# A change to a kernel

A Trainium2 kernel in raw Bass. Each change is traced through the code before it is run; then its result is given, and at the end why.

## The inputs

From the reference program:

~~~python
D_MODEL = 1024
BATCH = 1
SEQ = 512
DEPTH = 2
N_HEADS = 16
N_KV_HEADS = 2
HEAD_DIM = 64
GROUP = N_HEADS // N_KV_HEADS
ROT_DIM = HEAD_DIM // 4
ROPE_THETA = 500000.0
WINDOW = 128
BLOCK = 128
CONV_CH = D_MODEL // 2
CONV_WIDTH = 31
D_FF = -(-(8 * D_MODEL) // (3 * 256)) * 256
EPS = 1e-6
Q_W = N_HEADS * HEAD_DIM
KV_W = N_KV_HEADS * HEAD_DIM
IN_W = Q_W + 2 * KV_W + 2 * CONV_CH + 2 * D_MODEL
SPLITS = tuple(int(s) for s in np.cumsum([Q_W, KV_W, KV_W, CONV_CH, CONV_CH, D_MODEL])[:])
DEPTH_2 = 1
EXPAND = 2
D_MIX = EXPAND * D_MODEL
D_SSD = D_MIX // 2
D_SB = D_MIX - D_SSD
N_SSD_HEADS = D_SSD // HEAD_DIM
N_SB_HEADS = D_SB // HEAD_DIM
SSD_GROUPS = 2
SSD_STATE = 128
CONV_WIDTH_2 = 4
D_CONV = D_SSD + 2 * SSD_GROUPS * SSD_STATE
SSD_CHUNK = 128
SB_BLOCK = 128
D_FF_2 = -(-8 * D_MODEL // (3 * 256)) * 256
N_MOD = 6
IN_SPLITS = [int(s) for s in np.cumsum([D_SSD, D_CONV, N_SSD_HEADS, D_SB, D_SB])]
D_IN_PROJ = IN_SPLITS[-1] + D_SB
def setup_inputs(seed=0):
    out = dict(first_inputs(seed))
    for name, value in second_inputs(seed + 1).items():
        if name != "x":
            out[name + "_2"] = value
    return out
def setup_inputs(seed=0):
    import zlib
    import numpy as np
    out = dict(_drawn_inputs(seed))
    spreads = {}
    factors = {'norm_mix': 4.391,
     'q_norm': 8.0,
     'k_norm': 8.0,
     'sinks': 8.0,
     'conv_b': 2.93,
     'conv_ln_g': 5.027,
     'conv_ln_b': 5.571,
     'norm_ffn': 2.827,
     'b_ada_2': 5.878,
     'norm1_w_2': 8.0,
     'conv_b_2': 64.0,
     'd_skip_2': 200.0,
     'ssd_norm_w_2': 173.07,
     'q_norm_w_2': 80.627,
     'k_norm_w_2': 86.918,
     'norm2_w_2': 22.727}
    for name, (base, spread) in spreads.items():
        noise = np.random.default_rng([zlib.crc32(name.encode()), seed]).standard_normal(out[name].shape)
        drawn = base * np.exp(spread * noise) if base else spread * noise
        out[name] = __import__('jax').numpy.asarray(drawn.astype(out[name].dtype))
    for name, factor in factors.items():
        out[name] = (out[name] * factor).astype(out[name].dtype)
    return out
~~~

## The kernel

This version passes the check below. Parts that the changes do not touch are left out, as marked.

~~~python
import concourse.bass as bass
from concourse import mybir
from contextlib import ExitStack
F32, F32R, BF16, I32 = mybir.dt.float32, mybir.dt.float32r, mybir.dt.bfloat16, mybir.dt.int32
ACT, ALU = mybir.ActivationFunctionType, mybir.AluOpType
AX = mybir.AxisListType
P, T, D = 128, 512, 1024
KT = D // P
BLK = T // P
DEPTH = 2
HD, NH = 64, 16
FT = 22
# ... lines 13 to 15 left out
RW, RR = 4, 2
C_U, C_K, C_Q, C_V, C_GATE, C_CO, C_WO, C_GU, C_DN = 0, 8, 9, 17, 18, 34, 38, 46, 90
C_LAYER = 112
B_DT, B_XBC, B_Z, B_V, B_Q, B_K, B_WO, B_GU, B_DN = 0, 1, 13, 21, 29, 37, 45, 61, 105
C_BLOCK2 = C_LAYER * DEPTH
N_CHUNKS = C_BLOCK2 + 127
def columns(spec):
    at, out = 0, {}
# ... lines 24 to 33 left out
N_PARAMS = LAYER_COLS * DEPTH + MIX_COLS
CONSTS, N_CONSTS = columns([("ident", P), ("ones", P), ("halves", 64), ("later", P), ("keep", P), ("swap", P),
                            ("cos", T), ("sin", T)])
def build(nc, x_t, stream, ada, params, consts, masks, out_t):
    ctx = ExitStack()
    with ctx:
        def sb(name, shape, dt=F32, on=ctx):
            return on.enter_context(nc.sbuf_tensor(name, shape, dt))
        def stage(name):
            return ctx.enter_context(nc.semaphore(name))
# ... lines 44 to 52 left out
        raw = sb("raw", [P, RR, D])
        wh, wl = sb("wh", [P, RW, D], F32R), sb("wl", [P, RW, D], F32R)
        tmp = sb("tmp", [P, 6, T])
        par, cst = sb("par", [P, N_PARAMS]), sb("cst", [P, N_CONSTS])
# ... lines 57 to 60 left out
        mod = sb("mod", [P, 48])
# ... lines 62 to 86 left out
        with ExitStack() as region:
            ah, al = sb("ah", [P, FT * T], F32R, region), sb("al", [P, FT * T], F32R, region)
        with ExitStack() as region:
# ... lines 90 to 100 left out
            sb("under_v2", [P, BLK, D], F32, region)
# ... lines 102 to 107 left out
        with ExitStack() as region:
# ... lines 109 to 112 left out
            v2 = sb("v2", [P, BLK, D], F32, region)
# ... lines 114 to 117 left out
        bank = ctx.enter_context(nc.psum_tensor("bank", [P, 8, T], F32))
# ... lines 119 to 123 left out
        part_at = [slice(SB_FIRST, SB_ALL), slice(0, SB_FIRST)]
        part_cols = [SB_ALL - SB_FIRST, SB_FIRST]
        soft = [tmp_flat[:, 0:SB_ALL], sp1[:, 0:SB_ALL]]
        log1p = [tmp_flat[:, SB_ALL:2 * SB_ALL], ls1[:, :]]
        x_gained = v2[:, :, :].rearrange("p a b -> p (a b)").rearrange("p (a b) -> p a b", b=T)
        part_keys = [(2, 3), (1, 0)]
# ... lines 130 to 136 stand in the diff
        eps_ready = stage("eps_ready")
        consts_ready = stage("consts_ready")
        sq_ready, sq_used = stage("sq_ready"), stage("sq_used")
        root_ready, rstd_ready = stage("root_ready"), stage("rstd_ready")
        hh_ready, hl_ready = stage("hh_ready"), stage("hl_ready")
        x_new = stage("x_new")
# ... lines 143 to 154 left out
        stored = stage("stored")
# ... lines 156 to 177 left out
        down_ready = stage("down_ready")
# ... lines 179 to 184 left out
        def par_l(l, name, j=0, n=1):
            at = l * LAYER_COLS + LAYER_PARAMS[name][0] + j
            return par[:, at:at + n]
# ... lines 188 to 209 left out
        CB, MB, SB, RB = C_BLOCK2, DEPTH * M_LAYER, DEPTH * SQ_LAYER, ROOTS * DEPTH
# ... lines 211 to 213 left out
        XN = 16 * DEPTH
# ... lines 215 to 238 left out
        HEAD_BANK = [4 + j % 4 if j < 12 else 4 + j % 2 for j in range(16)]
        HEAD_FREE = {j: j - 3 if j < 14 else j - 1 for j in range(4, 16)} | {12: 9, 13: 10}
        SSD_BANK = {1: 7}
        MG2 = MB + M_OUT
# ... lines 243 to 248 stand in the diff
        norm1_gained = xg[:, :, :].rearrange("p a b -> p (a b)").rearrange("p (a b) -> p a b", b=T)
        norm1_root = [bank[:, 5, half_cols[0]], bank[:, 7, half_cols[1]]]
        norm1_sum = [bank[:, 4, half_cols[0]], bank[:, 6, half_cols[1]]]
        RSTD_AT = END_AT + BLK * NH
        norm1_shift = [bank[:, (MB + 2 + u % 2) % 4, half_cols[u // 2]] for u in range(4)]
# ... lines 254 to 256 left out
        def rotary(t, first, n):
            at = slice(R_AT + first, R_AT + first + n)
# ... lines 259 to 265 left out
            return bank[:, b:b + 2, :].rearrange("p a (c w d) -> p (a c) w d", c=2, w=2)[:, :, w, :]
        turned_bank = 5
        def gate_bank(g):
            return 4 if g % 2 else 6
        v_step = v_t[:, :].rearrange("p (a b) -> p a b", a=BLK)
# ... lines 271 to 279 stand in the diff
            first = CONSTS["keep"][0]
            sp.dma_start(cst[:, 0:first], consts[:, 0:first]).then_inc(consts_in, 16)
            sp.dma_start(par[:, KT:], params[:, KT:]).then_inc(params_in, 16)
            sp.dma_start(cst[:, first:], consts[:, first:]).then_inc(tables_in, 16)
            sp.dma_start(tmp[:, 4:6, :].rearrange("p a t -> p (a t)")[:, 0:5 * P], masks).then_inc(masks_in, 16)
            def refill(c):
                sp.wait_ge(lo_ready, c - RR + 1)
                sp.dma_start(raw[:, c % RR, :], stream[c]).then_inc(raw_in[c % RR], 16)
            def refills(first, end):
                passes = (end - first) // RR
                with sp.Fori(0, passes) as i:
                    for s in range(RR):
                        sp.wait_ge(lo_ready, i * RR + (first + s - RR + 1))
                        sp.dma_start(raw[:, (first + s) % RR, :], stream[bass.ds(i * RR + (first + s), 1)].rearrange("a p n -> p (a n)")).then_inc(raw_in[(first + s) % RR], 16)
                for c in range(first + passes * RR, end):
                    refill(c)
            def take_rows(l, t):
                b, i = R_BATCH[t]
                sp.wait_ge(lin_free, M_LAYER * l + (M_Q[t] if t < KT else M_KSPREAD) + 1)
                if b == 2:
                    sp.wait_ge(rows_back[0], 16 * len(R_TILES[0]) * (l + 1))
                at = i * R_ROWS
                sp.dma_start(rows_of(b, i), rotary(t, 0, R_ROWS)).then_inc(rows_in[b], 16)
                for n in range(4):
                    sp.dma_start(other_rows[b % 2][at + 8 * n:at + 8 * n + 8, :], rotary(t, 8 * (n ^ 1), 8)).then_inc(rows_in[b], 16)
            def rows_home(l, b):
                sp.wait_ge(turned_rows, 3 * l + b + 1)
                for i, t in enumerate(R_TILES[b]):
                    sp.dma_start(rotary(t, 0, R_ROWS), rows_of(b, i)).then_inc(rows_back[b], 16)
            done = 2 * RR
            for l in range(DEPTH):
# ... lines 311 to 319 left out
                        rows_home(l, 0)
                refills(c0 + C_V + ahead, c0 + C_GATE + 2 + ahead)
                rows_home(l, 1)
                refills(c0 + C_GATE + 2 + ahead, c0 + C_GATE + 4 + ahead)
# ... lines 324 to 333 stand in the diff
                pool.wait_ge(hi_ready, c + 1)
                nc.gpsimd.tensor_tensor(wl[:, slot, :], raw[:, raw_slot, :], wh[:, slot, :].bitcast(F32),
                                        ALU.subtract).then_inc(lo_ready, 1)
            def rests(first, end):
# ... lines 338 to 358 left out
            def step_values(l):
                pool.wait_ge(lin_free, M_LAYER * l + M_VT + 2)
                nc.gpsimd.tensor_tensor(v_step[:, 1:BLK, :], v[:, 1:BLK, :], v[:, 0:BLK - 1, :], ALU.subtract).then_inc(v_stepped, 1)
            done = 2
            pool.wait_ge(lo_ready, 2)
# ... lines 364 to 382 left out
            def ssd_rest(t):
                pool.wait_ge(ssdh_ready, t + 1)
                nc.gpsimd.tensor_tensor(sl_[:, t, :], z[:, t, :], sh_[:, t, :].bitcast(F32), ALU.subtract).then_inc(ssdl_ready, 1)
# ... lines 386 to 391 left out
            def square_rest(i):
                item = SB + S_HEADS + i
                pool.wait_ge(sq_ready, item + 1)
                nc.gpsimd.tensor_tensor(square_lo[:, i % 2, :], tmp[:, item % 2, :], square_hi[:, i % 2, :].bitcast(F32), ALU.subtract).then_inc(square_split, 1)
# ... lines 396 to 413 left out
            def soft_rest(t, p, e):
                pool.wait_ge(soft_ready, piece(t, p, e) + 1)
                nc.gpsimd.tensor_tensor(soft_lo[:, e, part_at[p]], soft[e][:, part_at[p]], soft_hi[:, e, part_at[p]].bitcast(F32), ALU.subtract).then_inc(soft_split, 1)
# ... lines 417 to 443 left out
            rests(c, N_CHUNKS)
        @block.scalar
        def _(act):
# ... lines 447 to 452 left out
            n_chunks = N_CHUNKS
            def round_chunk(c, wait_used=True):
                if isinstance(c, int) and c >= n_chunks:
                    return
                return round_slot(c, c % RW, c % RR, 16 * (c // RR + 1), wait_used)
            def round_slot(c, slot, raw_slot, landed, wait_used=True):
                act.wait_ge(raw_in[raw_slot], landed)
                if wait_used:
                    act.wait_ge(used, c - (RW - 1))
                af(wh[:, slot, :], raw[:, raw_slot, :], ACT.Copy).then_inc(hi_ready, 1)
# ... lines 463 to 465 left out
                af(tmp[:, item % 2, :], src, ACT.Square).then_inc(sq_ready, 1)
            def root_of(item, dst, src, mean):
                act.wait_ge(sq_used, item)
                af(dst, src, ACT.Sqrt, bias=eps[0:src.shape[0], :], scale=mean).then_inc(root_ready, 1)
# ... lines 470 to 493 stand in the diff
                mix_square(t)
            root_of_sum(1)
            act.wait_ge(params_in, 16)
            for l in range(DEPTH):
                c0, m0, s0 = l * C_LAYER, l * M_LAYER, l * SQ_LAYER
                if l:
                    for t in range(KT):
                        act.wait_ge(x_new, 16 * l - 8 + t + 1)
                        af(hh[:, t, :], x[:, t, :], ACT.Copy, scale=par_l(l, "norm_mix", t)).then_inc(hh_ready, 1)
                    for t in range(KT):
                        mix_square(t)
                    round_chunk(c0 + RW - 1)
# ... lines 506 to 508 left out
                def products(i):
                    n = PRODUCTS_AT.get(i, 0)
                    for j in range(multiplied[0], multiplied[0] + n):
                        act.wait_ge(glu_ready, CT * l + 2)
                        w = par_l(l, "conv_w", TAPS + j)
                        if j == 0:
                            af(conv[:, 1, :], glu[:, 1, 0:T], ACT.Identity, bias=par_l(l, "conv_b", 1), scale=w).then_inc(tap_ready, 1)
                        else:
                            if j > 4:
                                act.wait_ge(tap_added, N_ADDS * l + j - 4)
                            af(th[:, 0, 4 + (j - 1) % 4, :], glu[:, 1, j:j + T], ACT.Copy, scale=w).then_inc(tap_ready, 1)
# ... lines 520 to 533 left out
                for t in range(KT):
# ... lines 535 to 538 left out
                    af(q[:, t, :], bank[:, M_Q[t] % 4, :], ACT.Copy, scale=par_l(l, "qk_gain", 1 + t)).then_inc(lin_free, 1)
# ... lines 540 to 572 left out
                def merged_hi(m):
                    act.wait_ge(merged, KT * l + m + 1)
                    af(mh[:, m, :], tmp[:, 4 + m % 2, :], ACT.Copy, scale=0.5).then_inc(mh_ready, 1)
# ... lines 576 to 581 left out
                def probs_out(g):
# ... lines 583 to 585 left out
                    af(prob_t[:, g % 2, 0, :, :], bank[:, turned_bank, :].rearrange("p (a b) -> p a b", a=4), ACT.Copy).then_inc(turned_out, 1)
                def attention_out(g):
                    n, j = group(g)
                    act.wait_ge(pv_ready, 16 * l + g + 1)
                    af(q[:, 2 * j:2 * j + 2, n * P:n * P + P],
                       bank[:, 7, 0:2 * P].rearrange("p (a b) -> p a b", a=2), ACT.Copy).then_inc(pv_out, 1)
                for g in range(CO_FROM):
# ... lines 593 to 607 left out
                    if g == LN_HI:
                        for t in range(CT):
                            act.wait_ge(silu_ready, CT * l + t + 1)
                            af(ch[:, t, :], conv[:, t, :], ACT.Copy, scale=0.5).then_inc(ch_ready, 1)
# ... lines 612 to 636 left out
                for t in range(KT):
                    act.wait_ge(used, c0 + C_WO + t + 1)
                    round_chunk(c0 + C_WO + t + RW)
                    act.wait_ge(x_new, 16 * l + t + 1)
                    square(s0 + SQ_FFN + t, x[:, t, :])
                    af(hh[:, t, :], x[:, t, :], ACT.Copy, scale=par_l(l, "norm_ffn", t)).then_inc(hh_ready, 1)
# ... lines 643 to 646 left out
                with act.Fori(0, FT // 2) as i:
                    for p in range(2):
# ... lines 649 to 653 left out
                        af(ah[:, bass.ts(i * 2 + p, T)], tmp[:, 4 + p, :], ACT.Copy).then_inc(ah_ready, 1)
# ... lines 655 to 732 left out
            def y_root(g):
                act.wait_ge(y_summed, g + 1)
                af(bank[:, 4 + g, :], bank[:, 4 + g, :], ACT.Sqrt, bias=eps[:, :], scale=1.0 / (D // 2)).then_inc(root_ready, 1)
            for t in range(KT):
# ... lines 737 to 743 left out
                if t == 0:
                    for g in range(2):
                        act.wait_ge(bn_turned, g + 1)
                        af(bn[:, g, :, :].rearrange("p a b -> p (a b)"), bank[:, 4 + g, :], ACT.Copy).then_inc(bn_out, 1)
            def copy_v(t):
# ... lines 749 to 751 left out
                af(v_tmp[t % 2][:, :], bank[:, V_BANK[t % 2], :], ACT.Copy).then_inc(v2_copied, 1)
# ... lines 753 to 778 left out
            for t in range(KT):
# ... lines 780 to 784 left out
                af(sh_[:, t, :], z[:, t, :], ACT.Copy).then_inc(ssdh_ready, 1)
# ... lines 786 to 796 left out
            def heads_out(t):
                act.wait_ge(o_ready, t + 1)
                af(oh[:, t, :], bank[:, 7, :], ACT.Copy).then_inc(oh_ready, 1)
# ... lines 800 to 831 left out
            def gain_of(t):
                af(x_gained[:, t, :], x[:, t, :], ACT.Copy, scale=mod_gain[:, 1, t:t + 1]).then_inc(gained, 1)
            def last_square(h):
                af(tmp[:, (SB + S_NORM2 + KT - 1) % 2, half_cols[h]], x[:, KT - 1, half_cols[h]], ACT.Square).then_inc(sq_ready, 1)
            def norm2_root_of(h):
                act.wait_ge(sum_ready, N2 + 2 + h)
                af(norm2_root[h], norm2_sum[h], ACT.Sqrt, bias=eps[:, :], scale=1.0 / D).then_inc(root_ready, 1)
            for t in range(KT - 1):
                act.wait_ge(x_new, XN + t + 1)
# ... lines 841 to 847 left out
            for u in range(2 * KT):
                h, t = u // KT, u % KT
                act.wait_ge(xn_ready, 2 * KT + u + 1)
                af(hh[:, t, half_cols[h]], tmp[:, 2 + u % 4, half_cols[h]], ACT.Copy).then_inc(hh_ready, 1)
                if u == 1:
                    act.wait_ge(x_new, XN + KT)
# ... lines 854 to 861 left out
            with act.Fori(0, FT // 2) as i:
                for p in range(2):
# ... lines 864 to 869 left out
                    af(ah[:, bass.ts(i * 2 + p, T)], tmp[:, 4 + p, :], ACT.Copy).then_inc(ah_ready, 1)
            for kk in range(FT):
                round_chunk(CB + B_DN + kk + RW)
        @block.vector
        def _(dve):
            links = [0]
            tt, ts, stt = nc.vector.tensor_tensor, nc.vector.tensor_scalar, nc.vector.scalar_tensor_tensor
# ... lines 877 to 881 left out
            def invert(dst, src):
                roots[0] += 1
                dve.wait_ge(root_ready, roots[0])
                nc.vector.reciprocal(dst, src).then_inc(rstd_ready, 1)
# ... lines 886 to 894 left out
                    tt(root[:, :], root[:, :], tmp[:, (item + t) % 2, :], ALU.add).then_inc(sq_used, 1)
            def modulation_gain(n):
                if n == 0:
                    ts(q_gain[:, :], par_m("q_gain"), HD ** -0.5, None, ALU.mult)
# ... lines 899 to 907 stand in the diff
                    dve.wait_ge(hh_ready, 8 * nu + t + 1)
                    stt(hl[:, t, :], x[:, t, :], gain, hh[:, t, :].bitcast(F32), ALU.mult, ALU.subtract).then_inc(hl_ready, 1)
                def mix_add(t):
                    item = l * SQ_LAYER + SQ_MIX
                    dve.wait_ge(sq_ready, item + t + 1)
                    if t > 1:
# ... lines 914 to 926 stand in the diff
                    for t in range(2, 5):
                        gained_rest(2 * l, t, par_l(l, "norm_mix", t))
                    for t in range(1, 4):
                        mix_add(t)
                    gained_rest(2 * l, 5, par_l(l, "norm_mix", 5))
                    gained_rest(2 * l, 6, par_l(l, "norm_mix", 6))
                    for t in range(4, KT):
                        mix_add(t)
                    gained_rest(2 * l, 7, par_l(l, "norm_mix", 7))
# ... lines 936 to 945 left out
                link(ts(neg_sink[:, :], par_l(l, "sink", 0, NH), -1.0, None, ALU.mult))
                ts(par_l(l, "conv_w", 0, CT * TAPS), par_l(l, "conv_w", 0, CT * TAPS), 0.5, None, ALU.mult)
                link(nc.vector.memset(glu[:, :, 0:TAPS - 1], 0.0))
                dve.wait_ge(sum_ready, 2 * l + 1)
                ts(q_floor[:, :], bank[:, 5, 0:BLK], HD * EPS / D, HD * EPS * EPS, ALU.mult, ALU.add)
# ... lines 951 to 953 left out
                def taps(n):
                    for t, j in own[tapped[0]:tapped[0] + n]:
# ... lines 956 to 960 left out
                        if j == TAPS - 1:
                            ts(conv[:, t, :], acc, par_l(l, "conv_b", t), None, ALU.add).then_inc(conv_ready, 1)
                    tapped[0] += n
                for t in range(CT):
# ... lines 965 to 976 left out
                    stt(glu[:, t, TAPS - 1:], tmp[:, 2 + t % 2, :], 1.0, tmp[:, 5, :], ALU.add, ALU.mult).then_inc(glu_ready, 1)
# ... lines 978 to 983 left out
                for t in range(KT):
# ... lines 985 to 987 left out
                    if t == 2:
                        dve.wait_ge(k_spread, l + 1)
                        dve.wait_ge(lin_free, m0 + M_KSPREAD)
                        stt(k[:, :], k[:, :], par_l(l, "qk_gain", 0), bank[:, M_KSPREAD % 4, :], ALU.mult, ALU.mult).then_inc(lin_free, 1)
# ... lines 992 to 1009 left out
                def maxima(g):
# ... lines 1011 to 1025 left out
                    tt(pairs_of(sink_arg[:, s, :]), of_heads(par_l(l, "sink", 0, NH)), pairs_of(neg_max[:, s, :]), ALU.add).then_inc(max_ready, 1)
# ... lines 1027 to 1040 left out
                def gate_attention(m):
                    dve.wait_ge(gate_tanh, 16 * l + m + 1)
                    stt(q[:, m, :], th[:, 1, m, :], 1.0, q[:, m, :], ALU.add, ALU.mult).then_inc(gated, 1)
                def scaled_silu(t):
                    dve.wait_ge(conv_tanh, CT * l + t + 1)
                    stt(conv[:, t, :], tmp[:, LN_TMP[t], :], 1.0, conv[:, t, :], ALU.add, ALU.mult).then_inc(silu_ready, 1)
                def out_rest(t):
                    dve.wait_ge(ch_ready, CT * l + t + 1)
                    stt(cl[:, t, :], conv[:, t, :], 0.5, ch[:, t, :].bitcast(F32), ALU.mult, ALU.subtract).then_inc(cl_ready, 1)
                def gate_conv(m, b):
# ... lines 1051 to 1055 left out
                    stt(th[:, 0, m, :], th[:, 0, m, :], 1.0, bank[:, b, :], ALU.add, ALU.mult).then_inc(co_out, 1)
# ... lines 1057 to 1063 left out
                def merged_rest(m):
                    dve.wait_ge(mh_ready, KT * l + m + 1)
                    stt(ml[:, m, :], tmp[:, 4 + m % 2, :], 0.5, mh[:, m, :].bitcast(F32), ALU.mult, ALU.subtract).then_inc(ml_ready, 1)
# ... lines 1067 to 1333 left out
            def run_differences(t):
# ... lines 1335 to 1337 left out
                for e in range(2):
                    h, dst = 2 * t + e, within[t % 2][e]
# ... lines 1340 to 1346 left out
            def normed_y(t):
                stt(z[:, t, :], z[:, t, :], par_m("ssd_norm", t), bank[:, 4 + t // 4, :], ALU.mult, ALU.mult).then_inc(y_normed, 1)
# ... lines 1349 to 1390 left out
            def norm_head(i):
                dst, gain = (q2[:, i, :], q_gain[:, :]) if i < 8 else (k2[:, i - 8, :], par_m("k_gain"))
# ... lines 1393 to 1396 left out
                stt(dst, dst, gain, rstd_of, ALU.mult, ALU.mult).then_inc(qk2_normed, 1)
# ... lines 1398 to 1402 left out
            def add_ssd(t):
                dve.wait_ge(used, CB + B_WO + t + 1)
                stt(x[:, t, :], bank[:, SSD_BANK.get(t, 6), :], mod[:, 16 + t:17 + t], x[:, t, :], ALU.mult, ALU.add).then_inc(ssd_added, 1)
# ... lines 1406 to 1410 left out
            def absolute(t, p, e):
                dve.wait_ge(logit_ready, piece(t, p, e) + 1)
                ts(log1p[e][:, part_at[p]].bitcast(I32), logit[e][p].bitcast(I32), 0x7FFFFFFF, None, ALU.bitwise_and).then_inc(abs_ready, 1)
            def third_softplus(t, e):
                dve.wait_ge(log1p_ready, piece(t, 0, e) + 1)
                at, from_ = slice(SB_AT[3], SB_AT[3] + P), SB_BANK[e][3]
                stt(soft[e][:, at], flat[:, from_:from_ + P], 0.0, log1p[e][:, at], ALU.max, ALU.add).then_inc(third_ready, 1)
            def later_softplus(t, e):
# ... lines 1419 to 1423 left out
                stt(soft[e][:, at], flat[:, from_:from_ + 2 * P], 0.0, log1p[e][:, at], ALU.max, ALU.add).then_inc(soft_ready, 1)
            def first_softplus(t, e):
                dve.wait_ge(second_joined, 2 * t + e + 1)
                stt(soft_hi[:, e, part_at[1]], logit[e][1], 0.0, log1p[e][:, part_at[1]], ALU.max, ALU.add)
                stt(soft[e][:, part_at[1]], logit[e][1], 0.0, log1p[e][:, part_at[1]], ALU.max, ALU.add).then_inc(soft_ready, 1)
            def heads_out(t):
                dve.wait_ge(oh_ready, t + 1)
                tt(ol[:, t, :], bank[:, 7, :], oh[:, t, :].bitcast(F32), ALU.subtract).then_inc(ol_ready, 1)
# ... lines 1432 to 1463 left out
            for t in range(KT - 1):
                dve.wait_ge(used, CB + B_WO + KT + t + 1)
                stt(x[:, t, :], bank[:, t % 4 if t else 6, :], mod[:, 16 + t:17 + t], x[:, t, :], ALU.mult, ALU.add).then_inc(x_new, 1)
# ... lines 1467 to 1470 left out
            def shifted(u):
# ... lines 1472 to 1477 left out
                stt(tmp[:, 2 + u % 4, half_cols[h]], norm2_root[h], mod[:, 24 + t:25 + t], x_gained[:, t, half_cols[h]], ALU.mult, ALU.add).then_inc(xn_ready, 1)
            def shifted_rest(u):
                h, t = u // KT, u % KT
                dve.wait_ge(hh_ready, 8 * N2 + 8 + u + 1)
                tt(hl[:, t, half_cols[h]], tmp[:, 2 + u % 4, half_cols[h]], hh[:, t, half_cols[h]].bitcast(F32), ALU.subtract).then_inc(hl_ready, 1)
# ... lines 1483 to 1490 left out
            last_x(1, 6).then_inc(x_new, 1)
# ... lines 1492 to 1497 left out
            for h in range(2):
                invert(rstd[:, half_cols[h]], norm2_root[h])
            cg, pg = CB + B_GU, DEPTH * FT
            with dve.Fori(0, FT // 2) as i:
                for p in range(2):
# ... lines 1503 to 1505 left out
                    dve.wait_ge(used, i * 4 + (cg + 2 * p + 2))
                    tt(tmp[:, 4 + p, :], bank[:, 2 * p + 1, :], rstd[:, :], ALU.mult).then_inc(lin_free, 1)
                    dve.wait_ge(ffn_silu, i * 2 + (pg + p + 1))
                    dve.wait_ge(lin_free, i * 4 + (MG2 + 2 * p + 2))
# ... lines 1510 to 1521 stand in the diff
            def three(dst, slot, blk, xh, xl, start, stop):
                w = slice(blk * P, blk * P + P)
                mm(dst, wh[:, slot, w], xh, start=start, stop=False)
                mm(dst, wh[:, slot, w], xl, start=False, stop=False)
                return mm(dst, wl[:, slot, w], xh, start=False, stop=stop)
            def tile(c, slot, b, xh, xl, before=lambda kk: None):
                pe.wait_ge(lo_ready, c + 1)
                for kk in range(KT):
                    before(kk)
                    last = three(bank[:, b, :], slot, kk, xh[:, kk, :], xl[:, kk, :], kk == 0, kk == KT - 1)
                last.then_inc(used, 1)
            def sum_squares(item, dst, weights, start, stop):
                pe.wait_ge(sq_ready, item + 1)
                mm(dst, weights, tmp[:, item % 2, :], start=start, stop=stop).then_inc(sq_used, 1)
# ... lines 1536 to 1544 left out
            def two_tiles(c, xh, xl, before):
                for kk in range(6):
                    before(kk)
                    for s in range(2):
                        if kk == 0:
                            pe.wait_ge(lo_ready, c + s + 1)
# ... lines 1551 to 1557 left out
            def shared_tiles(c, banks, before, first=lambda s: None):
                for kk in range(6):
                    before(kk)
                    for s, b in enumerate(banks):
                        if kk == 0:
                            pe.wait_ge(lo_ready, c + s + 1)
# ... lines 1564 to 1571 left out
            for l in range(DEPTH):
                c0, m0, s0 = l * C_LAYER, l * M_LAYER, l * SQ_LAYER
                def lin(c, m, before=lambda kk: None):
                    if m >= 4:
                        pe.wait_ge(lin_free, m0 + m - 3)
                    elif l:
                        pe.wait_ge(x_new, 16 * l - 8 + m + 1)
# ... lines 1579 to 1593 left out
                if l:
                    shared_tiles(c0 + C_U, range(3), inputs_and_sum, lambda s: pe.wait_ge(x_new, 16 * l - 8 + s + 1))
                else:
                    def zeros(n):
                        for _ in range(n):
# ... lines 1599 to 1618 stand in the diff
                    zeros(2).then_inc(zeros_used, 1)
                    hi_hi(1, 0)
                    hi_hi(1, 1)
                    hi_lo(0, 1)
                    hi_lo(1, 0)
                    hi_lo(1, 1)
                    lo_hi(1, 0)
                    lo_hi(1, 1)
                    for kk in range(2, KT):
                        for s in range(2):
                            hi_hi(s, kk)
                            lo_hi(s, kk)
# ... lines 1631 to 1687 left out
                def out(m, b):
                    c = c0 + C_CO + m // 2
                    pe.wait_ge(lo_ready, c + 1)
# ... lines 1691 to 1772 left out
                for m in range(2, KT):
                    if m >= 4:
                        pe.wait_ge(x_new, 16 * l + m - 3)
# ... lines 1776 to 1778 left out
                for s in range(4):
                    pe.wait_ge(x_new, 16 * l + 4 + (M_GU + s) % 4 + 1)
# ... lines 1781 to 1789 left out
                def down(c, slot, at, start, stop, banks_free=None):
                    pe.wait_ge(lo_ready, c + 1)
                    for m in [4, 5, 6, 7, 0, 1, 2, 3] if start else range(KT):
                        if start and m == 0:
                            pe.wait_ge(*banks_free)
                        last = three(bank[:, m, :], slot, m, ah[:, at], al[:, at], start, stop)
                        if stop and m < KT - 1:
                            last.then_inc(down_ready, 1)
                    last.then_inc(used, 1)
                cd = c0 + C_DN
# ... lines 1800 to 1811 left out
            def last_two(m, first, width):
                ends = []
                for kk in (FT - 2, FT - 1):
                    at = slice(kk * T + first, kk * T + first + width)
                    slot, w, dst = (cd + kk) % RW, slice(m * P, m * P + P), bank[:, m, first:first + width]
# ... lines 1817 to 1998 left out
            def ssd_block(n):
                t, kk = n // KT, n % KT
                c = CB + B_WO + t
                if kk == 0:
                    pe.wait_ge(lo_ready, c + 1)
# ... lines 2004 to 2032 left out
            def heads_block(t, kk):
                c = CB + B_WO + KT + t
                if kk == 0:
                    pe.wait_ge(lo_ready, c + 1)
# ... lines 2037 to 2116 left out
            for t in range(2, KT - 1):
                if t >= 5:
                    pe.wait_ge(x_new, XN + t - 3)
                c = CB + B_WO + KT + t
                tile(c, c % RW, t % 4, oh, ol)
            def norm2_squares(h):
# ... lines 2123 to 2126 left out
                mm(norm2_sum[h], ones, tmp[:, (SB + S_NORM2 + KT - 1) % 2, half_cols[h]], start=False, stop=True).then_inc(sum_ready, 1)
            c = CB + B_WO + 2 * KT - 1
            pe.wait_ge(lo_ready, c + 1)
            pe.wait_ge(x_new, XN + KT - 4)
            pe.wait_ge(ssd_added, KT)
            for h, b in enumerate([(KT - 1) % 4, 6]):
                for kk in range(KT):
                    if h == 1 and kk == 4:
                        norm2_squares(0)
                    last = three(bank[:, b, half_cols[h]], c % RW, kk, oh[:, kk, half_cols[h]], ol[:, kk, half_cols[h]], kk == 0, kk == KT - 1)
                last.then_inc(used if h else half_ready, 1)
            cg, pg = CB + B_GU, DEPTH * FT
            for u in range(2 * KT):
# ... lines 2140 to 2143 left out
                for i in range(3):
                    if u == 0:
                        pe.wait_ge(lo_ready, cg + i + 1)
                        pe.wait_ge(x_new, XN + KT - 1)
                    last = three(bank[:, i, half_cols[h]], (cg + i) % RW, kk, hh[:, kk, half_cols[h]], hl[:, kk, half_cols[h]], kk == 0, kk == KT - 1)
                    if u == 2 * KT - 1:
                        last.then_inc(used, 1)
            pe.wait_ge(x_new, XN + KT)
            tile(cg + 3, (cg + 3) % RW, 3, hh, hl)
            with pe.Fori(1, FT // 2) as i:
# ... lines 2154 to 2157 left out
            pe.wait_ge(al_ready, pg + 1)
            cd = CB + B_DN
            down(cd, cd % RW, bass.ts(0, T), True, False, (lin_free, MG2 + 2 * FT))
            pe.wait_ge(al_ready, pg + FT)
# ... lines 2162 to 2168 stand in the diff
    heads = np.arange(NH * HD).reshape(NH, HD)
    pairs = np.stack([heads[:NH // 2], heads[NH // 2:]], axis=1).reshape(-1)
    def tiles(w):
        kt, nt = w.shape[0] // P, w.shape[1] // P
# ... lines 2173 to 2175 left out
    def weave(a, b):
        return np.stack([a, b], axis=1).reshape(-1, P, D)
# ... lines 2178 to 2180 left out
    for l in range(DEPTH):
        w = f["w_in"][l]
        at = np.cumsum([0, NH * HD, P, P, CT * P, CT * P, D, D])
        wq, wk, wv, wu, wug, wga, wgb = (w[:, a:b] for a, b in zip(at[:-1], at[1:]))
        co = tiles(f["w_conv_out"][l][:, pairs]).reshape(4, 2, P, CT * P).transpose(0, 2, 1, 3).reshape(4, P, D)
        gu = f["w_gate_up"][l]
        chunks += [weave(tiles(wug), tiles(wu)), tiles(wk[:, turned]), tiles(wq[:, turned_pairs]), tiles(wv), tiles(wga[:, pairs]), tiles(wgb[:, pairs]),
                   co, tiles(f["w_out"][l][pairs]), weave(tiles(gu[:, :FT * P]), tiles(gu[:, FT * P:])),
                   f["w_down"][l].reshape(FT, P, D)]
        two = lambda g: np.concatenate([g, g])[:, None]
        cols += [col(f["norm_mix"][l]), col(f["norm_ffn"][l]), two(f["k_norm"][l])[turned], np.repeat(two(f["q_norm"][l])[turned], 8, axis=1),
# ... lines 2192 to 2195 left out
    at = np.cumsum([0, D, XT * P, NH, D, D, D])
# ... lines 2197 to 2206 left out
    stream = np.concatenate(chunks)
    par = np.concatenate(cols, axis=1)
# ... lines 2209 to 2229 left out
    for at in range(0, P, 16):
# ... lines 2231 to 2238 left out
    x_t = f["x"][0].T.reshape(KT, P, T).transpose(1, 0, 2)
# ... lines 2240 to 2251 left out
    args.append(nc.dram_tensor("out_t", (P, KT, T), F32, kind="ExternalOutput").ap())
# ... lines 2253 to 2256 left out
~~~

## The check

Each version is built for the chip and then run in the instruction-level simulator with its race detector on. The run must end, and the outputs must be finite and agree with the reference within bounds. A version can fail by a data race, a semaphore race, a deadlock, NaN or inf, wrong values, a read of memory that it has not written, or a refusal by the build. The simulator fills memory that was never written with NaN and refuses most reads of bytes that still belong to an earlier tile.

## Change 1, to the kernel above

~~~diff
--- before.py
+++ after.py
@@ -130,7 +130,9 @@
         logit = [[flat[:, SB_BANK[e][2]:SB_BANK[e][2] + part_cols[0]], flat[:, SB_BANK[e][0]:SB_BANK[e][0] + part_cols[1]]] for e in range(2)]
         norm_in, params_in, consts_in, tables_in, masks_in = (stage(n) for n in ("norm_in", "params_in", "consts_in", "tables_in", "masks_in"))
         zeros_ready, zeros_used = stage("zeros_ready"), stage("zeros_used")
-        x_in = [stage(f"x_in{i}") for i in range(4)]
+        x_in = [stage(f"x_in{i}") for i in range(5)]
+        half_in = [stage(f"half_in{i}") for i in range(2)]
+        half_hi, half_lo, end_half = stage("half_hi"), stage("half_lo"), stage("end_half")
         raw_in = [stage(f"raw_in{i}") for i in range(RR)]
         hi_ready, lo_ready = stage("hi_ready"), stage("lo_ready")
         used = stage("used")
@@ -243,6 +245,9 @@
         END_AT = 2 * BLK * NH
         acc_of = lambda i: bank[:, 4 + i % 3, :]
         half_cols = [slice(0, T // 2), slice(T // 2, T)]
+        chunk_half = [slice(0, D // 2), slice(D // 2, D)]
+        X_TILES = [(0, 1), (1, 2), (2, 4), (4, 6), (6, 8)]
+        X_LOAD = {t: i for i, (a, b) in enumerate(X_TILES) for t in range(a, b)}
         norm2_root = [bank[:, 5, half_cols[0]], bank[:, 6, half_cols[1]]]
         norm2_sum = [bank[:, 4, half_cols[0]], bank[:, 7, half_cols[1]]]
         norm1_squares = [xc[:, i, :] for i in range(KT)]
@@ -271,9 +276,20 @@
         block = ctx.enter_context(nc.Block())
         @block.sync
         def _(sp):
-            sp.dma_start(raw[:, 0, :], stream[0]).then_inc(raw_in[0], 16)
-            sp.dma_start(par[:, 0:KT], params[:, 0:KT]).then_inc(norm_in, 16)
-            sp.dma_start(raw[:, 1, :], stream[1]).then_inc(raw_in[1], 16)
+            def load_half(s, n):
+                at = chunk_half[n]
+                sp.dma_start(raw[:, s, at], stream[s][:, at]).then_inc(raw_in[s] if n else half_in[s], 16)
+            def load_x(i):
+                a, b = X_TILES[i]
+                sp.dma_start(x[:, a:b, :], x_t[:, a:b, :]).then_inc(x_in[i], 16)
+            load_half(0, 0)
+            load_x(1)
+            load_half(1, 0)
+            load_x(2)
+            load_half(0, 1)
+            load_x(3)
+            load_half(1, 1)
+            load_x(4)
             for s in range(RR):
                 sp.wait_ge(lo_ready, s + 1)
                 sp.dma_start(raw[:, s, :], stream[RR + s]).then_inc(raw_in[s], 16)
@@ -324,10 +340,13 @@
                 rows_home(l, 2)
                 done = c0 + C_GATE + 4 + ahead
             refills(done, N_CHUNKS)
-            for t in range(KT):
+            for t in range(KT - 1):
                 sp.wait_ge(x_new, XN + 8 + t + 1)
                 sp.dma_start(out_t[:, t, :], x[:, t, :]).then_inc(stored, 16)
-            sp.wait_ge(stored, 16 * KT)
+            for h in range(2):
+                sp.wait_ge(x_new, XN + 8 + KT + h)
+                sp.dma_start(out_t[:, KT - 1, half_cols[h]], x[:, KT - 1, half_cols[h]]).then_inc(stored, 16)
+            sp.wait_ge(stored, 16 * (KT + 1))
         @block.gpsimd
         def _(pool):
             def rest(c, slot, raw_slot):
@@ -470,24 +489,35 @@
             def root_of_sum(n):
                 act.wait_ge(sum_ready, n)
                 af(root[:, :] if n <= N1 else bank[:, 5, :], bank[:, 4, :], ACT.Sqrt, bias=eps[:, :], scale=1.0 / D).then_inc(root_ready, 1)
-            for j in range(4):
-                act.dma_start(x[:, 2 * j:2 * j + 2, :], x_t[:, 2 * j:2 * j + 2, :]).then_inc(x_in[j], 16)
+            act.dma_start(par[:, 0:KT], params[:, 0:KT]).then_inc(norm_in, 16)
+            act.dma_start(x[:, 0:1, :], x_t[:, 0:1, :]).then_inc(x_in[0], 16)
+            def round_half(s, n):
+                at = chunk_half[n]
+                act.wait_ge(raw_in[s] if n else half_in[s], 16)
+                af(wh[:, s, at], raw[:, s, at], ACT.Copy).then_inc(hi_ready if n else half_hi, 1)
             def first_gained(t):
-                act.wait_ge(x_in[t // 2], 16)
+                act.wait_ge(x_in[X_LOAD[t]], 16)
                 af(hh[:, t, :], x[:, t, :], ACT.Copy, scale=par_l(0, "norm_mix", t)).then_inc(hh_ready, 1)
             def mix_square(t):
                 af(q[:, t, :] if t else bank[:, 4, :], x[:, t, :], ACT.Square).then_inc(sq_ready, 1)
             act.wait_ge(eps_ready, 1)
             link(af(touched[:, :], eps[:, :], ACT.Sqrt))
-            round_chunk(0, False)
+            round_half(0, 0)
             act.wait_ge(norm_in, 16)
             first_gained(0)
             first_gained(1)
-            round_chunk(1, False)
-            for t in range(2, KT):
-                first_gained(t)
+            round_half(1, 0)
+            first_gained(2)
+            first_gained(3)
+            round_half(0, 1)
+            first_gained(4)
+            first_gained(5)
+            round_half(1, 1)
+            first_gained(6)
+            first_gained(7)
+            mix_square(0)
             round_chunk(2, False)
-            for t in range(4):
+            for t in range(1, 4):
                 mix_square(t)
             round_chunk(3, False)
             for t in range(4, KT):
@@ -899,9 +929,10 @@
                 stt(mod_gain[:, n, :], mod[:, 24 * n + 8:24 * n + 16], 1.0, par_m(f"norm{n + 1}", 0, KT), ALU.add, ALU.mult).then_inc(mod_ready, 1)
             nc.vector.memset(eps[:, :], EPS).then_inc(eps_ready, 1)
             nc.vector.memset(win_mask[:, :], 0.0).then_inc(zeros_ready, 1)
-            def first_rest(c):
-                dve.wait_ge(hi_ready, c + 1)
-                tt(wl[:, c, :], raw[:, c, :], wh[:, c, :].bitcast(F32), ALU.subtract).then_inc(lo_ready, 1)
+            def first_rest(c, n):
+                at = chunk_half[n]
+                dve.wait_ge(hi_ready if n else half_hi, c + 1)
+                tt(wl[:, c, at], raw[:, c, at], wh[:, c, at].bitcast(F32), ALU.subtract).then_inc(lo_ready if n else half_lo, 1)
             for l in range(DEPTH):
                 c0, m0 = l * C_LAYER, l * M_LAYER
                 def gained_rest(nu, t, gain):
@@ -914,13 +945,19 @@
                         dve.wait_ge(sq_used, item + t)
                     tt(root[:, :] if t == KT - 1 else bank[:, 4, :], bank[:, 4, :], q[:, t, :], ALU.add).then_inc(sq_used, 1 if t > 1 else 2)
                 if l == 0:
-                    first_rest(0)
+                    first_rest(0, 0)
                     dve.wait_ge(norm_in, 16)
                     gained_rest(0, 0, par_l(0, "norm_mix", 0))
                     gained_rest(0, 1, par_l(0, "norm_mix", 1))
-                    first_rest(1)
-                    for t in range(2, KT):
-                        gained_rest(0, t, par_l(0, "norm_mix", t))
+                    first_rest(1, 0)
+                    gained_rest(0, 2, par_l(0, "norm_mix", 2))
+                    gained_rest(0, 3, par_l(0, "norm_mix", 3))
+                    first_rest(0, 1)
+                    gained_rest(0, 4, par_l(0, "norm_mix", 4))
+                    gained_rest(0, 5, par_l(0, "norm_mix", 5))
+                    first_rest(1, 1)
+                    gained_rest(0, 6, par_l(0, "norm_mix", 6))
+                    gained_rest(0, 7, par_l(0, "norm_mix", 7))
                     for t in range(1, KT):
                         mix_add(t)
                 else:
@@ -1510,12 +1547,16 @@
                     tt(tmp[:, 4 + p, :], tmp[:, 4 + p, :], tmp[:, 2 + p, :], ALU.mult).then_inc(ffn_act, 1)
                     dve.wait_ge(ah_ready, i * 2 + (pg + p + 1))
                     tt(al[:, bass.ts(i * 2 + p, T)], tmp[:, 4 + p, :], ah[:, bass.ts(i * 2 + p, T)].bitcast(F32), ALU.subtract).then_inc(al_ready, 1)
-            for t in range(KT):
-                if t < KT - 1:
-                    dve.wait_ge(down_ready, (KT - 1) * DEPTH + t + 1)
+            for t in range(KT - 1):
+                dve.wait_ge(down_ready, (KT - 1) * DEPTH + t + 1)
+                stt(x[:, t, :], bank[:, t, :], mod[:, 40 + t:41 + t], x[:, t, :], ALU.mult, ALU.add).then_inc(x_new, 1)
+            t = KT - 1
+            for h, at in enumerate(half_cols):
+                if h:
+                    dve.wait_ge(used, N_CHUNKS)
                 else:
-                    dve.wait_ge(used, N_CHUNKS)
-                stt(x[:, t, :], bank[:, t, :], mod[:, 40 + t:41 + t], x[:, t, :], ALU.mult, ALU.add).then_inc(x_new, 1)
+                    dve.wait_ge(end_half, 1)
+                stt(x[:, t, at], bank[:, t, at], mod[:, 40 + t:41 + t], x[:, t, at], ALU.mult, ALU.add).then_inc(x_new, 1)
         @block.tensor
         def _(pe):
             mm = nc.tensor.matmul
@@ -1599,20 +1640,20 @@
                             last = mm(bank[:, 7, :], win_mask[:, 0:P], win_mask[:, :], start=True, stop=True)
                         return last
                     def hi_hi(s, kk):
-                        pe.wait_ge(hi_ready, s + 1)
+                        pe.wait_ge(half_hi if kk < KT // 2 else hi_ready, s + 1)
                         pe.wait_ge(hh_ready, kk + 1)
                         return mm(bank[:, s, :], wh[:, s, kk * P:kk * P + P], hh[:, kk, :], start=kk == 0, stop=False)
                     def lo_hi(s, kk):
-                        pe.wait_ge(lo_ready, s + 1)
+                        pe.wait_ge(half_lo if kk < KT // 2 else lo_ready, s + 1)
                         return mm(bank[:, s, :], wl[:, s, kk * P:kk * P + P], hh[:, kk, :], start=False, stop=False)
                     def hi_lo(s, kk):
                         pe.wait_ge(hl_ready, kk + 1)
                         return mm(bank[:, s, :], wh[:, s, kk * P:kk * P + P], hl[:, kk, :], start=False, stop=kk == KT - 1)
                     pe.wait_ge(zeros_ready, 1)
-                    zeros(20)
+                    zeros(13)
                     hi_hi(0, 0)
+                    lo_hi(0, 0)
                     zeros(1)
-                    lo_hi(0, 0)
                     hi_hi(0, 1)
                     lo_hi(0, 1)
                     hi_lo(0, 0)
@@ -2162,7 +2203,15 @@
             with pe.Fori(0, (FT - 2) // RW) as i:
                 for s in range(RW):
                     down(i * RW + (cd + 1 + s), (cd + 1 + s) % RW, bass.ts(i * RW + (1 + s), T), False, False)
-            down(cd + FT - 1, (cd + FT - 1) % RW, bass.ts(FT - 1, T), False, True)
+            c, at = cd + FT - 1, slice((FT - 1) * T, FT * T)
+            pe.wait_ge(lo_ready, c + 1)
+            for m in range(KT - 1):
+                three(bank[:, m, :], c % RW, m, ah[:, at], al[:, at], False, True).then_inc(down_ready, 1)
+            for h in range(2):
+                at, w, dst = slice((FT - 1) * T + h * T // 2, (FT - 1) * T + (h + 1) * T // 2), slice((KT - 1) * P, D), bank[:, KT - 1, half_cols[h]]
+                mm(dst, wh[:, c % RW, w], ah[:, at], start=False, stop=h > 0, skip_group_check=h > 0)
+                mm(dst, wh[:, c % RW, w], al[:, at], start=False, stop=h > 0, skip_group_check=h > 0)
+                mm(dst, wl[:, c % RW, w], ah[:, at], start=False, stop=True, skip_group_check=h > 0).then_inc(used if h else end_half, 1)
 def arrange(inputs):
     import numpy as np
     f = {name: np.asarray(a) for name, a in inputs.items()}
~~~

### Trace

1. Hunks in order.
 - Semaphores: `x_in` grows from 4 to 5; `half_in[2]`, `half_hi`, `half_lo`, `end_half` are new.
 - Names: `chunk_half`, `X_TILES`, `X_LOAD`.
 - SP start: chunks 0 and 1 load in halves into `raw`; x loads 1 to 4 move to SP.
 - SP end: the last `out_t` tile is stored in two halves.
 - ACT start: it issues the `par[:, 0:KT]` and x tile 0 loads; `round_half`; `mix_square(0)` moves ahead of `round_chunk(2)`.
 - DVE start: `first_rest(c, n)` by halves.
 - DVE end: the last residual add is split in two.
 - PE start: `hi_hi`/`lo_hi` wait on half semaphores; 13 zero matmuls where 20 stood.
 - PE end: the last down chunk is written out, with bank 7 in two column halves.

2. Do the half loads cover what is read? `chunk_half` is columns 0:512 and 512:1024. Blocks kk = 0..3 end at column 512, and `kk < KT // 2` selects kk = 0..3. `load_half(s, 0)` raises `half_in[s]` to 16 and `load_half(s, 1)` raises `raw_in[s]` to 16. `round_half` waits on the one belonging to its half, so each in-flight half has its own semaphore, as the Trainium skill's DMA page asks.

3. Are the chunk counts intact? ACT order is (0,0), (1,0), (0,1), (1,1), so `half_hi` goes 1, 2 and then `hi_ready` goes 1, 2. DVE follows the same order: `half_lo` 1, 2, then `lo_ready` 1, 2. For s = 1, kk = 2 PE waits `half_hi >= 2`; for s = 1, kk = 5 it waits `hi_ready >= 2`. `hi_lo` has no weight wait, but the printed calls follow a `hi_hi` of the same s and kk. The pool still starts at `pool.wait_ge(lo_ready, 2)`, so its increments do not meet the DVE ones. The counts agree.

4. Can SP overwrite `raw[:, 0, :]` too early? The refill waits `lo_ready >= 1`, raised by `first_rest(0, 1)`. That follows `first_rest(0, 0)` on DVE, and ACT's reads of both halves precede the DVE waits. The `raw_in[0]` increment to 32 therefore comes after ACT's wait for 16, and `round_chunk(2)` asks for 32. This closes.

5. Is there a cycle at the start? SP issues all eight loads without waiting. ACT's DMAs precede its waits. `first_gained(0)` needs `x_in[0]`, tile 1 needs `x_in[1]`, tiles 2 and 3 need `x_in[2]`, and so on to `x_in[4]` for tiles 6 and 7. DVE needs `half_hi` 1, `hh_ready` 1 and 2, `half_hi` 2, `hh_ready` 3 and 4, `hi_ready` 1, exactly ACT's production order. ACT's `round_chunk(2, False)` needs the refill, which needs `lo_ready` 1, reached with what ACT has already issued. No cycle appears.

6. Does the moved `mix_square(0)` collide? It writes bank 4. The first printed DVE use of bank 4 is `mix_add(1)`, which waits `sq_ready` for item t = 1, later on ACT. The printed PE zero matmuls write bank 7. x tile 0 is in place by `x_in[0]`. The number of squares is unchanged. Fewer zero matmuls alter only time, and `zeros(2).then_inc(zeros_used, 1)` remains.

7. Final counts. `down_ready` receives 7 increments from m = 0..6, as `if stop and m < KT - 1` gave. `used` still receives one, from h = 1. On DVE `x_new` rises to XN+15 over seven tiles, then XN+16 and XN+17. SP waits `XN + 8 + KT + h`, that is XN+16 and XN+17. Stores are 7 + 2 = 9, and the wait is `16 * (KT + 1)` = 144. These agree.

8. Final slices and accumulation. With FT = 22, h = 0 takes columns 10752:11008 and h = 1 takes 11008:11264, matching `(FT - 1) * T` and `FT * T`. The weight slice is 896:1024. All matmuls have `start=False`, so no `first_mm` clears the bits; each half adds to its own columns of bank 7. h = 0 marks `stop=True` on its third matmul, and h = 1 carries `skip_group_check`. The Trainium skill's PSUM page says `last_mm` has no effect on the bits, so the arithmetic is right. Whether the group check accepts the half-width h = 0 without the skip cannot be read from printed lines.

9. Does DVE touch bank 7 while PE still writes it? PE's h = 0 ends with `.then_inc(used if h else end_half, 1)`, so `end_half` reaches 1 after the third of six matmuls. PE then issues, with no wait, three matmuls into `bank[:, KT - 1, half_cols[1]]`: bank 7, columns 256:512, all 128 partitions. DVE has `dve.wait_ge(end_half, 1)` and then `stt(x[:, t, at], bank[:, t, at], ...)` with t = 7: a read of bank 7, columns 0:256, all partitions. Its only order against PE is with h = 0. The `used >= N_CHUNKS` wait stands only before the second half.

10. Are disjoint columns enough? The Trainium skill's PSUM page says a TensorE write and a VectorE read in the same bank and 32-partition quadrant at once raise a collision, and that disjoint columns of the bank still collide. A bank here is `T` = 512 fp32, exactly 2 KiB, so both halves lie in one bank. In contrast, the existing split at the second norm uses `enumerate([(KT - 1) % 4, 6])`, banks 3 and 6, and `norm2_sum` puts its halves in banks 4 and 7. The final split has no such separation.

11. Could timing hide it? At h = 0's end DVE may still be on tile 6, having been freed by `down_ready` for m = 6 only three half-width matmuls earlier. On such a schedule the read might fall after h = 1. That is chance: no semaphore makes DVE wait, so the two accesses remain unordered. Before the change, the read of bank 7 waited for `used >= N_CHUNKS`, after every write.

12. Remaining ends. SP's store of half 0 of x tile 7 may run beside DVE's write of half 1; these are different SBUF bytes. The SP wait for XN+16 follows the half-0 write. `mod` and `x` operands keep their partitions. Nothing else opens.

13. Weighing. The start-up split closes by its half semaphores, and the end counts agree. The standing fault is bank 7: DVE reading its first half while PE is free to write its second half. A detector that treats PSUM by bank would report it as an unordered bank conflict; one that looks only at bytes or at actual overlap could let it through, and the values would then be right. The forecast is a data race on bank 7 at the last tile.

Verdict before the run: it fails with a data race (chance of passing: 27 in 100).

### Result

The version failed with a data race.

~~~text
PsumBankConflict: PSUM bank conflict (core 0): DVE READ(bank) and the earlier PE WRITE(bank) both use PSUM bank 7, partitions 0-31, and nothing orders them: the earlier instruction is PE instruction #9758 and engine DVE is only synchronized with PE instructions through #9755.
Prior Instruction I-14254 :  PE Matmult out=[dt.float32@bank_set+3840:[[4096, 128], [1, 256]]] in=[dt.float32r@ah_set+11008:[[11264, 128], [1, 256]], dt.float32r@wl_set+2944:[[4096, 128], [1, 128]]] start_tensor_calc=False stop_tensor_calc=True tile_size=(128, 128) tile_position=(0, 0)  update:S[used]++1
Current Instruction I-6871 : DVE TensorScalarPtr wait:S[end_half]>=1 out=[dt.float32@x_set+3584:[[4096, 128], [1, 256]]] in=[dt.float32@bank_set+3584:[[4096, 128], [1, 256]], dt.float32@mod_set+47:[[48, 128], [1, 1]], dt.float32@x_set+3584:[[4096, 128], [1, 256]]] op0=AluOpType.mult reverse0=False op1=AluOpType.add reverse1=False apply_transpose=False is_tensor_scalar_addr=False is_scalar_tensor_tensor=True is_tensor_tensor_scan=False negate_second_output=False  update:S[x_new]++1
~~~

## Trying a fix

Steps 9 and 10 found it: DVE's read after `end_half` is synchronized through PE #9755, while #9758, the h = 1 `wl` matmul, writes bank 7 at +3840. The last chunk's second half needs another bank; bank 0 is free once DVE has added tile 0.

~~~diff
--- before.py
+++ after.py
@@ -345,5 +345,5 @@
                 sp.dma_start(out_t[:, t, :], x[:, t, :]).then_inc(stored, 16)
             for h in range(2):
-                sp.wait_ge(x_new, XN + 8 + KT + h)
+                sp.wait_ge(x_new, XN + 8 + KT + 2 * h)
                 sp.dma_start(out_t[:, KT - 1, half_cols[h]], x[:, KT - 1, half_cols[h]]).then_inc(stored, 16)
             sp.wait_ge(stored, 16 * (KT + 1))
@@ -1552,10 +1552,11 @@
                 stt(x[:, t, :], bank[:, t, :], mod[:, 40 + t:41 + t], x[:, t, :], ALU.mult, ALU.add).then_inc(x_new, 1)
             t = KT - 1
-            for h, at in enumerate(half_cols):
-                if h:
-                    dve.wait_ge(used, N_CHUNKS)
-                else:
-                    dve.wait_ge(end_half, 1)
+            dve.wait_ge(end_half, 1)
+            for at in half_cols:
                 stt(x[:, t, at], bank[:, t, at], mod[:, 40 + t:41 + t], x[:, t, at], ALU.mult, ALU.add).then_inc(x_new, 1)
+            dve.wait_ge(x_new, XN + 8 + KT + 1)
+            dve.wait_ge(used, N_CHUNKS)
+            at = half_cols[1]
+            stt(x[:, t, at], bank[:, 0, at], mod[:, 40 + t:41 + t], x[:, t, at], ALU.mult, ALU.add).then_inc(x_new, 1)
         @block.tensor
         def _(pe):
@@ -2209,8 +2210,9 @@
                 three(bank[:, m, :], c % RW, m, ah[:, at], al[:, at], False, True).then_inc(down_ready, 1)
             for h in range(2):
-                at, w, dst = slice((FT - 1) * T + h * T // 2, (FT - 1) * T + (h + 1) * T // 2), slice((KT - 1) * P, D), bank[:, KT - 1, half_cols[h]]
-                mm(dst, wh[:, c % RW, w], ah[:, at], start=False, stop=h > 0, skip_group_check=h > 0)
-                mm(dst, wh[:, c % RW, w], al[:, at], start=False, stop=h > 0, skip_group_check=h > 0)
-                mm(dst, wl[:, c % RW, w], ah[:, at], start=False, stop=True, skip_group_check=h > 0).then_inc(used if h else end_half, 1)
+                at = slice((FT - 1) * T + h * T // 2, (FT - 1) * T + (h + 1) * T // 2)
+                if h:
+                    pe.wait_ge(x_new, XN + 8 + 1)
+                last = three(bank[:, 0 if h else KT - 1, half_cols[h]], c % RW, KT - 1, ah[:, at], al[:, at], h > 0, True)
+                last.then_inc(used if h else end_half, 1)
 def arrange(inputs):
     import numpy as np
~~~

After `end_half`, PE no longer writes bank 7, and DVE adds both its halves while PE forms the last term in bank 0, after `x_new` XN+9. DVE's three adds reach XN+16, XN+17 and XN+18; SP waits for the first and last, and DVE's own wait orders the two writes. The main risk is the group tracker: columns 256:512 of bank 7 see no stop of their own. A second fault at the start could also show. Chance of passing: 77 in 100.

The patched version passed the check.

The passing run confirms that no unordered access to bank 7 is left, and that the group tracker accepts bank 7's second half read without a stop of its own. The patched version was not run on a chip. The patch cures the fault and keeps the early add. It gives up one addition into a single accumulator: DVE adds the second half in two steps, and PE waits for tile 0's add. Another bank was not strictly needed: a wait of DVE for `used` before both adds, or a wait of PE for the add of the first half before it writes the second, would also order the accesses. The first of these takes back the early add.

## Why change 1 failed

Between two engines, PSUM must be ordered by bank and 32-partition quadrant, not by column. The rule is the Trainium skill's PSUM page: such a collision ends with error 1004, and the read mostly returns wrong data. A chip is at risk whenever the two accesses overlap; this kernel was not run on one. Before the change, the one wait on `used` put all writes to the bank before its read.

The trace in hindsight. The forecast was right. Step 9 decided it, and step 10 supplied the rule; both hold. The 144 of the stores and the `x_new` counts up to XN+17 recount correctly for the failing version; the patched version raises `x_new` to XN+18.

The result settles step 13's doubt: the detector goes by bank and partitions, whatever the columns. It also settles step 8's: the group check accepted h = 0 without `skip_group_check`, since the simulator ran its matmuls through #9755 and came to the race report. The patched version keeps the split start of steps 2 to 6, and it passed, so that part stands in the simulator.

To carry over. When a PSUM tile's last accumulation is split by columns so that a reader can start early, check that the halves lie in different banks (or quadrants), or that a semaphore orders the read against every write of the other half, whichever of the two comes first.
